# A change to a kernel

A Trainium2 kernel in raw Bass. Each change is traced through the code before it is run; then its result is given, and at the end why.

## The inputs

From the reference program:

~~~python
D_MODEL = 1024
BATCH = 1
SEQ = 256
DEPTH = 1
N_MEM = 256
D_MIX = D_MODEL
D_MLSTM = D_MIX // 2
N_MLSTM_HEADS = 4
MLSTM_HEAD_DIM = D_MLSTM // N_MLSTM_HEADS
MLSTM_CHUNK = 128
CONV_WIDTH = 5
D_GMLP = D_MIX - D_MLSTM
N_GMLP_GROUPS = 4
GMLP_GROUP_DIM = D_GMLP // N_GMLP_GROUPS
GMLP_CHUNK = 128
N_GATES = 4 * N_MLSTM_HEADS
PROJ_COLS = 4 * D_MLSTM + N_GATES + 2 * D_GMLP
N_XATTN_HEADS = 4
XATTN_HEAD_DIM = D_MODEL // N_XATTN_HEADS
N_EXPERT_GROUPS = 4
EXPERTS_PER_GROUP = 8
N_EXPERTS = N_EXPERT_GROUPS * EXPERTS_PER_GROUP
TOP_K_IN_GROUP = 2
D_EXPERT = D_MODEL // 2
MOE_BLOCK = 128
RMS_EPS = 1e-6
LN_EPS = 1e-5
NEG_INIT = -1e30
DEPTH_2 = 2
N_BRANCHES = 3
NORM_EPS = 1e-6
D_HYENA = 512
HYENA_EMB_DIM = 33
HYENA_FILTER_ORDER = 64
HYENA_FAST_DECAY_PCT = 0.3
HYENA_SLOW_DECAY_PCT = 1.5
HYENA_DECAY_TARGET = 1e-2
GLA_HEADS = 4
GLA_KEY_DIM = 512
GLA_VALUE_DIM = 512
GLA_HEAD_K = GLA_KEY_DIM // GLA_HEADS
GLA_HEAD_V = GLA_VALUE_DIM // GLA_HEADS
GLA_CHUNK = 64
def setup_inputs(seed=0):
    out = dict(first_inputs(seed))
    for name, value in second_inputs(seed + 1).items():
        if name != "x":
            out[name + "_2"] = value
    return out
def setup_inputs(seed=0):
    import zlib
    import numpy as np
    out = dict(_drawn_inputs(seed))
    spreads = {}
    factors = {'conv_b': 4.993, 'b_rg': 8.0, 'ln_v_b': 5.698}
    for name, (base, spread) in spreads.items():
        noise = np.random.default_rng([zlib.crc32(name.encode()), seed]).standard_normal(out[name].shape)
        drawn = base * np.exp(spread * noise) if base else spread * noise
        out[name] = jnp.asarray(drawn.astype(out[name].dtype))
    for name, factor in factors.items():
        out[name] = (out[name] * factor).astype(out[name].dtype)
    return out
~~~

## The kernel

This version passes the check below. Parts that the changes do not touch are left out, as marked.

~~~python
import math
from contextlib import ExitStack
import numpy as np
import concourse.bass as bass
from concourse import mybir
from concourse.alu_op_type import AluOpType as ALU
ACT = mybir.ActivationFunctionType
AX = mybir.AxisListType
F32 = mybir.dt.float32
F32R = mybir.dt.float32r
I32 = mybir.dt.int32
U32 = mybir.dt.uint32
# ... lines 13 to 15 left out
UNIT = 2048
NEG = -1e30
CAP = 64
NPAIR = 16
DFF = 2816
NFF = DFF // 128
class Lane:
    def __init__(self, name, sem):
        self.name, self.sem, self.count, self.ops, self.waited = name, sem, 0, [], {}
    def wait(self, *marks):
        for m in marks:
# ... lines 27 to 31 left out
            sem, value = m
            if self.waited.get(id(sem), 0) < value:
                self.waited[id(sem)] = value
                self.ops.append((lambda e, s=sem, v=value: e.wait_ge(s, v), None, 0))
    def run(self, op, *marks):
        self.wait(*marks)
        self.count += 1
        self.ops.append((op, self.sem, 1))
        return (self.sem, self.count)
# ... lines 41 to 45 left out
    def last(self):
        return (self.sem, self.count)
    def play(self, e):
        for op, sem, inc in self.ops:
            ins = op(e)
            if sem is not None:
                ins.then_inc(sem, inc)
class Flow:
    def __init__(self, sem):
        self.sem, self.count = sem, 0
    def start(self, lane, out, src, *marks):
        lane.wait(*marks)
        self.count += 16
        lane.ops.append((lambda e: e.dma_start(out, src), self.sem, 16))
        return (self.sem, self.count)
class Vec(Lane):
    def tt(self, out, a, b, op, *marks):
        return self.run(lambda e: e.tensor_tensor(out, a, b, op), *marks)
    def ts(self, out, a, s1, op0, s2, op1, *marks):
        if op1 is None:
            return self.run(lambda e: e.tensor_scalar(out, a, s1, None, op0), *marks)
        return self.run(lambda e: e.tensor_scalar(out, a, s1, s2, op0, op1), *marks)
    def stt(self, out, a, s, b, op0, op1, *marks):
        return self.run(lambda e: e.scalar_tensor_tensor(out=out, in0=a, scalar=s, in1=b, op0=op0, op1=op1), *marks)
    def copy(self, out, a, *marks):
        return self.run(lambda e: e.tensor_copy(out, a), *marks)
    def red(self, out, a, op, *marks):
        return self.run(lambda e: e.tensor_reduce(out, a, AX.X, op), *marks)
    def scan(self, out, a, b, init, op0, op1, *marks):
        return self.run(lambda e: e.tensor_tensor_scan(out, a, b, init, op0, op1), *marks)
    def recip(self, out, a, *marks):
        return self.run(lambda e: e.reciprocal(out, a), *marks)
    def fill(self, out, v, *marks):
        return self.run(lambda e: e.memset(out, v), *marks)
class Act(Lane):
    def fn(self, out, a, func, *marks, bias=0.0, scale=1.0, accum=None):
        def op(e):
            kw = {}
            if accum is not None:
                kw["accum_out"] = accum
            if func == ACT.Copy:
                return e.activation(out, a, func, scale=scale, **kw)
            return e.activation(out, a, func, bias=bias, scale=scale, **kw)
        return self.run(op, *marks)
    loaded = None
    def table(self, name):
        if name == self.loaded:
            return
        self.loaded = name
        self.raw(lambda e: e.preload_act_table_set(name))
class Pe(Lane):
    def mm(self, out, lhsT, rhs, start, stop, *marks, mark=False, pos=None, loose=False):
        def op(e):
            kw = {}
            if pos is not None:
                kw["tile_position"] = pos
            if loose:
                kw["skip_group_check"] = True
            return e.matmul(out, lhsT, rhs, start=start, stop=stop, **kw)
        if mark:
            return self.run(op, *marks)
        self.quiet(op, *marks)
        return None
    def tr(self, out, a, ident, *marks, mark=False):
        op = lambda e: e.transpose(out, a, ident)
        if mark:
            return self.run(op, *marks)
        self.quiet(op, *marks)
        return None
class Slot:
    def __init__(self, ap):
        self.ap, self.free = ap, []
class Turns:
    def __init__(self, slots):
        self.slots, self.at = slots, 0
    def take(self):
        s = self.slots[self.at % len(self.slots)]
        self.at += 1
        return s
class Weights:
    def __init__(self, sp, units):
        self.sp, self.units = sp, units
        self.slots, self.flows, self.idle = [], [], []
        self.home, self.ready, self.at, self.again = {}, {}, 0, []
    def add(self, ap, sem, home, *marks):
        i = len(self.slots)
        s = Slot(ap)
        s.free, s.home = list(marks), home
        self.slots.append(s)
        self.flows.append(Flow(sem))
        self.idle.append(i)
# ... lines 137 to 143 stand in the diff
            self.idle.remove(i)
            s = self.slots[i]
            self.home[self.at] = i
            self.ready[self.at] = self.flows[i].start(self.sp, s.ap[:, 0:src.shape[1]], src, s.free)
            self.at += 1
    def ap(self, u):
        return self.slots[self.home[u]].ap
    def release(self, u, *marks):
        i = self.home[u]
        self.slots[i].free = list(marks)
        if self.slots[i].home != "twice":
            self.idle.append(i)
        elif i not in self.again:
            self.again.append(i)
            self.idle.append(i)
        self.pump()
class Split:
    def __init__(self, w, act, vec, pieces, pairs):
        self.w, self.act, self.vec, self.pieces = w, act, vec, pieces
        self.pairs = pairs
        self.free = [[] for _ in pairs]
        self.marks, self.half, self.done_to, self.next = {}, [], 0, 0
        self.hold = len(pieces)
    def hi(self):
        g = self.next
        u, off, n, closes = self.pieces[g]
        hi, lo = self.pairs[g % len(self.pairs)]
        raw, busy = self.w.ap(u)[:, off:off + n], self.free[g % len(self.pairs)]
        a = self.act.fn(hi[:, 0:n], raw, ACT.Copy, self.w.ready[u], busy)
        self.half.append((g, hi[:, 0:n], lo[:, 0:n], raw, a, busy))
        self.next += 1
    def lo(self):
        g, hi, lo, raw, a, busy = self.half.pop(0)
        u, off, n, closes = self.pieces[g]
        d = self.vec.tt(lo, raw, hi.bitcast(F32), ALU.subtract, a, self.w.ready[u], busy)
        self.marks[g] = [a, d]
        if closes:
            self.w.release(u, d)
    def ahead(self, last):
        while self.next <= last and self.next < self.hold and self.next - len(self.pairs) < self.done_to:
            if self.half:
                self.lo()
            if self.pieces[self.next][0] not in self.w.ready:
                return
            self.hi()
    def fill(self, last):
        while self.next <= last and self.next - len(self.pairs) < self.done_to:
            n = self.next
            self.ahead(n)
            if self.next == n:
                break
        while self.half:
            self.lo()
    def get(self, g):
        self.ahead(g + len(self.pairs) - 1)
        while g not in self.marks:
            if not self.half:
                self.hi()
            self.lo()
        hi, lo = self.pairs[g % len(self.pairs)]
        return hi, lo, self.marks[g]
    def done(self, g, mark):
        self.free[g % len(self.pairs)] = [mark]
        self.done_to = g + 1
def vec_columns():
    names = [("g_mix", 8), ("g_mem", 8), ("g_xattn", 8), ("g_moe", 8), ("g_final", 8), ("g_both", 8), ("conv_w", 40),
             ("conv_b", 8), ("g_head", 4), ("gate_i", 1), ("gate_f", 1), ("means", 16)]
    for l in range(2):
        names += [(f"{n}{l}", c) for n, c in
                  (("mix_pre", 8), ("mix_post", 8), ("ffn_pre", 8), ("ffn_post", 8), ("hy_w", 36), ("hy_b", 12),
                   ("f_b1", 1), ("f_r1", 1), ("f_b2", 1), ("f_r2", 1), ("hy_bias", 4), ("gla_b", 8),
                   ("gla_n", 1), ("pool_s", 4), ("ff_w", 66), ("ff_b", 22))]
    at, cols = 0, {}
    for n, c in names:
        cols[n] = (at, c)
        at += c
    return cols, at
class Map:
    BASE = 16512
    def __init__(self, nc):
        self.nc, self.n = nc, 0
    def at(self, off, shape, dt=F32):
        self.n += 1
        size = int(np.prod(shape[1:])) * 4
        assert off % 32 == 0 and self.BASE + off + size <= 229344, (off, size)
        return self.nc.alloc_sbuf_tensor_at(f"m{self.n}", shape, dt, offset=self.BASE + off)
class Places:
    pass
KB = 1024
O_VEC = 0
O_ID = 2 * KB
O_X = 3584 + 512
O_HL = O_X + 8 * KB
NHL = 5
O_A = O_HL + NHL * 8 * KB
# ... lines 239 to 244 left out
def setup(kn, nc, d, out, ctx):
    kn.nc, kn.d, kn.out = nc, d, out
    sem = lambda n: ctx.enter_context(nc.semaphore(n))
    kn.pe = Pe("tensor", sem("s_pe"))
    kn.act = Act("scalar", sem("s_act"))
    kn.vec = Vec("vector", sem("s_vec"))
    kn.pool = Vec("gpsimd", sem("s_pool"))
    kn.sp = Lane("sync", sem("s_sp"))
    kn.sem = sem
    kn.nflow, kn.k_mark = 0, []
    m = kn.m = Map(nc)
    kn.ps = ctx.enter_context(nc.psum_tensor("ps", [128, 8, 512], F32))
    cols, n = vec_columns()
    kn.cols = cols
    kn.vecs = m.at(O_VEC, [128, n])
    kn.ident = m.at(O_ID, [128, 128])[:, :]
    mean = m.at(O_ID + 512, [128, 256])
    kn.mean, kn.headmean, kn.means = mean[:, 0:128], mean[:, 128:256], []
    for a, value in ((kn.mean, 1.0 / D), (kn.headmean, 1.0 / 128)):
        kn.means.append(kn.vec.fill(a, value))
    kn.x = m.at(O_X, [128, 8, T])
    kn.x_mark = [[] for _ in range(8)]
    kn.A_hi = m.at(O_A, [128, 8, T], F32R)
    kn.A_lo = m.at(O_A + 8 * KB, [128, 8, T], F32R)
    kn.A_free, kn.A_mark = [], [None] * 8
    sq = m.at(O_SQ, [128, 2, 2 * T])
    kn.sq = Turns([Slot(sq[:, i, :]) for i in range(2)])
    tm = m.at(O_TMP, [128, NTMP, T])
    kn.tmp = Turns([Slot(tm[:, i, :]) for i in range(NTMP)])
    rs = m.at(O_RS, [128, 2, T])
    kn.rs = Turns([Slot(rs[:, i, :]) for i in range(2)])
    kn.bank = [Slot(kn.ps[:, b, 0:256]) for b in range(8)]
    kn.hs_free, kn.sm_free, kn.w_free = [[], []], [], [[], []]
def dense_banks(kn, *banks):
    kn.dense = Turns([kn.bank[b] for b in banks])
def flow(kn):
    kn.nflow += 1
    return Flow(kn.sem(f"s_d{kn.nflow}"))
def load(kn, lane, out, src, *marks):
    return flow(kn).start(lane, out, src, *marks)
def v(kn, name, j=0, p=128):
    at, n = kn.cols[name]
    return kn.vecs[0:p, at + j:at + j + 1]
def ended(kn):
    return [l.last() for l in (kn.pe, kn.act, kn.vec, kn.pool) if l.count] + kn.k_mark
def squares(kn, x, mark, first, last, s_ps):
    q = kn.sq.take()
    a = kn.act.fn(q.ap[:, 0:T], x, ACT.Square, mark, q.free)
    w = kn.pe.mm(s_ps.ap, kn.mean, q.ap[:, 0:T], first, last, a, s_ps.free, kn.means, mark=True)
    q.free = [w]
    return w
def square2(kn, x2, marks, ring=None):
# ... lines 297 to 302 left out
def mean2(kn, sq, first, last, s_ps):
    q, a = sq
    for n in range(2):
        w = kn.pe.mm(s_ps.ap, kn.mean, q.ap[:, n * T:(n + 1) * T], first and n == 0, last and n == 1, a, s_ps.free,
                     kn.means, mark=True)
    q.free = [w]
# ... lines 309 to 317 left out
    s_ps.free = [a]
# ... lines 319 to 322 left out
def split_to(kn, hi, lo, src, free, *marks, scale=1.0):
    a = kn.act.fn(hi, src, ACT.Copy, free, *marks, scale=scale)
    if scale == 1.0:
        return [a, kn.vec.tt(lo, src, hi.bitcast(F32), ALU.subtract, a, free, *marks)]
    return [a, kn.vec.stt(lo, src, scale, hi.bitcast(F32), ALU.mult, ALU.subtract, a, free, *marks)]
def normed(kn, xs, marks, gain, r, r_mark, hi, lo, free, between={}):
# ... lines 329 to 331 left out
        t.free = [d]
        out.append([a, d])
    last = None
    for k in range(8):
# ... lines 336 to 338 left out
        if last:
            low(*last)
        last = (k, t, a)
        if k in between:
            between[k]()
    low(*last)
    r.free = [d]
    return out
def three(kn, out, w_hi, w_lo, x_hi, x_lo, first, last, marks, mark=False):
    kn.pe.mm(out, w_hi, x_hi, first, False, *marks)
    kn.pe.mm(out, w_hi, x_lo, False, False)
    return kn.pe.mm(out, w_lo, x_hi, False, last, mark=mark)
def fm_tile(kn, g, hi, lo, marks, order=range(8), out=None):
    w_hi, w_lo, wm = kn.split.get(g)
# ... lines 353 to 356 left out
    for i, k in enumerate(order):
        mk = three(kn, s.ap, w_hi[:, k, :], w_lo[:, k, :], hi[:, k, :], lo[:, k, :],
                        i == 0, i == len(order) - 1, [wm, marks[k], s.free], mark=i == len(order) - 1)
    kn.split.done(g, mk)
    return s, mk
def fm_group(kn, g, n, hi, lo, marks):
    tiles = []
    for i in range(n):
        w_hi, w_lo, wm = kn.split.get(g + i)
# ... lines 366 to 370 left out
    for i in range(n):
        kn.split.done(g + i, out[i][1])
    return out
def tok_tiles(kn, g, hi, lo, marks):
    ss = [kn.dense.take(), kn.dense.take()]
    out = []
    for half in range(2):
        w_hi, w_lo, wm = kn.split.get(g + half)
# ... lines 379 to 389 left out
        kn.split.done(g + half, mk)
# ... lines 391 to 398 left out
    kn.c1 = nxt([128, 4 * 128 + 64 + 32])
    kn.rows = nxt([128, 2 * 512 + 36])
    kn.w_s = nxt([128, 4, 128])
    kn.b_s = nxt([1, 4, 128])
    kn.w_r = nxt([128, 8, 36])
    o_m = o
    kn.M_hi, kn.M_lo = nxt([128, 8, T], F32R), nxt([128, 8, T], F32R)
    kn.so, kn.gu = nxt([128, 4, T]), nxt([128, 4, T])
    kn.gv = nxt([128, 2, 512])
    kn.vx = nxt([128, 2, 4, 130])
    kn.o_early, kn.o_late = o_m, o
    kn.qk = nxt([128, 8, T])
    kn.o_x = o
    kn.xk, kn.xv = nxt([128, 8, T]), nxt([128, 2, 1024])
    kn.memt = kn.m.at(o - 8 * KB, [128, 8, T])
    kn.rw = nxt([64, 5, T])
    kn.nm = nxt([64, 384])
    kn.rt = nxt([128, 4, 64])
    kn.wp = [nxt([128, 2, 768]) for _ in range(2)]
    kn.hs = [nxt([128, 2, 128]) for _ in range(2)]
    kn.sm = nxt([128, 64])
    kn.o_ring = o
    kn.tri, kn.ones = kn.c1[:, 0:128], kn.c1[:, 128:256]
    kn.neg_f, kn.neg_b = kn.c1[:, 256:384], kn.c1[:, 384:512]
    kn.iota, kn.iota_e = kn.c1[:, 512:576], kn.c1[:, 576:608]
def first_loads(kn):
    d, sp, w = kn.d, kn.sp, kn.w
    kn.x_mark = []
# ... lines 427 to 430 left out
    kn.v_mark = [load(kn, sp, kn.vecs[:], d["vec"])]
    w.pump(2)
    kn.c_mark = [load(kn, sp, kn.ident, d["ident"])]
    kn.c1_mark = [load(kn, sp, kn.c1[:], d["c1"])]
    w.pump(3)
    kn.mem_mark = load(kn, sp, kn.memt[:], d["mem"])
# ... lines 437 to 440 left out
def mixer(kn):
# ... lines 442 to 447 left out
    kn.split.ahead(0)
    r, rm = rstd(kn, s, w, 1e-6)
    A = (kn.A_hi, kn.A_lo)
    am = normed(kn, X, kn.x_mark, "g_mix", r, rm, *A, [],
                {2: kn.split.hi, 3: kn.split.lo, 4: kn.split.hi, 5: kn.split.lo})
    dense_banks(kn, 0, 1, 2, 3, 4, 5)
    one = vec.fill(kn.vx[:, :, :, 128:129], 1.0)
    kn.g = 0
# ... lines 456 to 463 left out
    def vx(u):
        for c, (s, mk) in enumerate(tok_tiles(kn, kn.g, *A, am)):
# ... lines 466 to 471 left out
    def gv(u):
        for c, (s, mk) in enumerate(tok_tiles(kn, kn.g, *A, am)):
# ... lines 474 to 479 left out
    kn.g = 3
# ... lines 481 to 485 left out
        s.free = [a]
        a = act.fn(t.ap, t.ap, ACT.Ln, a, bias=1.0)
        a = act.fn(kn.so[:, len(so_mark), :], t.ap, ACT.Exp, a, scale=-1.0)
        t.free = [a]
# ... lines 490 to 502 left out
    kn.m_marks = normed(kn, M, [kn.mem_mark] * 8, "g_mem", r, rm, kn.M_hi, kn.M_lo, [])
# ... lines 504 to 515 left out
        s.free = [a]
        gu_mark.append(a)
    kn.A_free = [mk]
# ... lines 519 to 545 left out
        kn.ms_mark = pe.mm(kn.bank[7].ap, kn.mean, q.ap[:, 0:T], j == 0, j == 7, q.free, kn.bank[7].free, mark=True)
        return kn.ms_mark
    residual_tiles(kn, *A, done, [4, 5, 6, 7, 0, 1, 2, 3], mean)
    kn.A_free = [pe.last()]
# ... lines 550 to 557 left out
        q.free = [take(j, q)]
# ... lines 559 to 564 left out
        s.free = [d]
        kn.x_mark[j] = d
        q = sq[j] = kn.sq.take()
        q.free = [kn.act.fn(q.ap[:, 0:T], kn.x[:, j, :], ACT.Square, d, q.free)]
# ... lines 569 to 578 left out
    s.free = [a, d]
# ... lines 580 to 582 left out
        t.free = th.free = [done[j]]
# ... lines 584 to 590 left out
    s.free = [a0, a1]
# ... lines 592 to 610 left out
def gate_columns(kn, rows):
    pe, act, vec = kn.pe, kn.act, kn.vec
    p = kn.ps[:, 7, 0:256].rearrange("p (a c) -> p a c", c=64)
    for i, k in enumerate(("r", "negm")):
        src, m0 = rows[k]
        for c in range(2):
            w = pe.tr(p[:, 2 * i + c, :], src[:, c * 128:(c + 1) * 128], kn.ident[0:64, 0:64], m0, kn.c_mark,
# ... lines 618 to 620 left out
    kn.bank[7].free = [b]
# ... lines 622 to 651 left out
    kn.bank[2].free = [d[-1]]
    return dict(P=P, d=d)
def read_out(kn, h, st, v_mark):
# ... lines 655 to 658 left out
    for c in range(2):
        parts = [[(0, c * 128)], [(0, 384), (1, 512)]] if c == 0 else [[(0, 128), (1, 256)], [(1, 640)]]
        for z, lst in enumerate(parts):
            for i, (j, o) in enumerate(lst):
# ... lines 663 to 679 left out
    sq.free = sc
    kn.bank[5].free = kn.bank[6].free = [e, a]
# ... lines 682 to 685 left out
    kn.sm_free = [e]
# ... lines 687 to 696 left out
    kn.bank[7].free = [d]
    mk = split_to(kn, kn.A_hi[:, h, :], kn.A_lo[:, h, :], t.ap, kn.A_free, d)
    t.free = mk
# ... lines 700 to 712 left out
    return kn.act.fn(rs, rs, ACT.Exp, a, scale=-0.5)
# ... lines 714 to 729 left out
    s.free = [d]
    mk = split_to(kn, kn.A_hi[:, 4 + i, :], kn.A_lo[:, 4 + i, :], t.ap, kn.A_free, d)
    t.free = mk
    return mk
def kv_place(kn, mem_read):
    kn.xk_mark, kn.xv_mark, kn.mem_read = [None] * 8, [[] for _ in range(4)], mem_read
# ... lines 736 to 738 left out
    s.free, kn.xk_mark[j] = [a], a
def kv_val(kn, u, later=False):
    tiles = tok_tiles(kn, kn.g, kn.M_hi, kn.M_lo, kn.m_marks)
    kn.g += 2
    def keep():
        for c, (s, mk) in enumerate(tiles):
# ... lines 745 to 748 left out
def xattn(kn, once):
# ... lines 750 to 756 left out
    at = lambda name: kn.vecs[:, kn.cols[name][0]:kn.cols[name][0] + 8]
# ... lines 758 to 761 left out
    kn.r_mark = [vec.ts(kn.w_r[:, k, :], kn.w_r[:, k, :], v(kn, "g_moe", k), ALU.mult, None, None, kn.c1_mark, kn.v_mark)
                 for k in range(8)]
    q, q_mark = kn.qk, []
    free = pe.last()
# ... lines 766 to 770 left out
        s.free = [a]
# ... lines 772 to 802 left out
        kn.bank[4].free = [d]
# ... lines 804 to 827 left out
    A_read = pe.last()
# ... lines 829 to 831 left out
    kn.ht_mark = []
# ... lines 833 to 849 left out
def place_moe(kn):
# ... lines 851 to 856 left out
    kn.ht_hi, kn.ht_lo = nxt([128, 2, 1024], F32R), nxt([128, 2, 1024], F32R)
    kn.xe = [m.at(O_A + 8 * KB * i, [128, 8, 256]) for i in range(2)]
    kn.y_hi, kn.y_lo = m.at(kn.o_late, [128, 1024], F32R), m.at(kn.o_late + 4 * KB, [128, 1024], F32R)
    kn.L = nxt([128, 2, 36])
    kn.rv = nxt([128, 8, 2, 32])
    kn.rs2 = nxt([128, 16, 2])
    kn.n_it = nxt([128, 1], I32)
    kn.pos, kn.wt = nxt([128, 2, 32]), nxt([128, 2, 32])
    kn.o_round = o
    kn.S = nxt([128, 2, 256], F32R)
    kn.ST = [nxt([128, 2, T], F32R) for _ in range(2)]
    kn.ws = [nxt([128, 4]) for _ in range(2)]
    kn.sg = nxt([128, 512])
    kn.he = nxt([128, 512])
    kn.heT = nxt([128, 4, 128])
    assert o <= kn.o_ring, (o, kn.o_ring)
def first_of(kn, out, vals, top, iota, eq, n, *marks):
    vec = kn.vec
    d = vec.tt(eq, vals, top, ALU.is_ge, *marks)
# ... lines 876 to 882 left out
def router(kn):
# ... lines 884 to 887 left out
    a = act.fn(r, mc, ACT.Ln, pe.last(), begin, bias=const(kn, 1e-6))
# ... lines 889 to 891 left out
    kn.bank[6].free = d
    kn.rt_mark = a
# ... lines 894 to 931 left out
    kn.wt_mark = vec.tt(kn.wt[:], V[4], V[5], ALU.add, d4, d5)
    d = vec.stt(kn.pos[:], p[:, 0:2, :], 1.0, A, ALU.add, ALU.mult, mk)
    kn.pos_mark = vec.ts(kn.pos[:], kn.pos[:], -1.0, ALU.add, None, None, d)
    t = kn.rs2[:, 14, :]
    d = vec.red(t[:, 0:1], p[:, 2, :], ALU.max, mk)
    kn.bank[6].free = [d]
# ... lines 938 to 944 left out
    kn.n_mark = vec.copy(kn.n_it[:], u[:, 0:1], d1)
def experts(kn, u0, side, rest, before_last):
# ... lines 947 to 951 left out
    free = dict(S=[], sg=[], he=[], heT=[], y=[])
    kn.turns = Turns([bk[6], bk[7]])
# ... lines 954 to 962 left out
    def gather(q, half):
        xe = kn.xe[q % 2]
        for b in (4, 5):
            for kk in range(2):
                k = 4 * half + 2 * (b - 4) + kk
                for c in range(2):
                    for i, ht in enumerate((kn.ht_hi, kn.ht_lo)):
# ... lines 970 to 973 left out
            src = ps[:, b, :].rearrange("p (k s) -> p k s", k=2)
            if b == 4:
                e = [act.fn(xe[:, k + n, :], src[:, n, :], ACT.Copy, mk, xe_free.get(q - 2, []), scale=v(kn, "g_moe", k + n))
                     for n in range(2)]
            else:
                at = kn.cols["g_moe"][0] + k
                g = kn.vecs[:, at:at + 2].unsqueeze(2).to_broadcast([128, 2, 256])
                e = [vec.tt(xe[:, k:k + 2, :], src, g, ALU.mult, mk, xe_free.get(q - 2, []))]
# ... lines 982 to 999 left out
        t.free = [a]
# ... lines 1001 to 1003 left out
        tw.free = d
# ... lines 1005 to 1036 left out
        t.free = [a]
# ... lines 1038 to 1088 left out
    for p in range(NPAIR):
# ... lines 1090 to 1092 left out
        ahead = p % 2 == 0 and p + 2 < NPAIR
# ... lines 1094 to 1106 left out
        if p == NPAIR - 1:
# ... lines 1108 to 1110 left out
    combine(NPAIR - 1, 0)
    combine(NPAIR - 1, 1)
def count_rounds(kn):
    kn.rounds, kn.reg = {}, {}
# ... lines 1115 to 1123 left out
def overflow(kn):
    ps, w2 = kn.ps, kn.d["w2"].rearrange("q u p w -> p q u w")
# ... lines 1126 to 1133 left out
    S, Sw, SwT, Sr = nxt([128, 2, 128], F32R), nxt([128, 2, 128]), nxt([128, T]), nxt([128, 1])
    sg, h, hT = nxt([128, 512]), nxt([128, 512]), nxt([128, 4, 128])
    xe, y = kn.m.at(O_A, [128, 8, 128]), kn.m.at(kn.o_late, [128, 1024])
    assert o <= kn.o_ring
    wb = kn.m.at(kn.o_early, [128, 4, UNIT])
    chain, fetched, over = kn.sem("s_chain"), kn.sem("s_fetched"), kn.sem("s_over")
# ... lines 1140 to 1150 left out
    step(P, *[mm(ps[:, 4 + k // 4, (k % 4) * 128:(k % 4) * 128 + 128], ht[:, c, k * 128:(k + 1) * 128], S[:, c, :],
                 c + i == 0, c + i == 2) for k in range(8) for c in range(2) for i, ht in enumerate((kn.ht_hi, kn.ht_lo))],
# ... lines 1153 to 1157 left out
    def fetch(a):
        step(Q, lambda e, q: e.dma_start(wb[:].unsqueeze(1), w2[:, bass.ds(q, 1), a:a + 4, :]))
# ... lines 1160 to 1186 left out
    def play(lane):
        def run(e):
            with kn.rounds[lane.name]:
                reg = kn.reg[lane.name]
                with e.If_ne(reg, 0):
                    for sem, value in begin:
                        e.wait_ge(sem, value)
                    if lane is V:
                        for i, op in enumerate(prelude):
                            op(e).then_inc(chain, 1)
                    base = len(prelude)
                    with e.Fori(0, reg) as r:
                        with e.Fori(0, NPAIR) as q:
                            fetches = 0
                            for i, (who, ops) in enumerate(steps):
# ... lines 1202 to 1205 left out
                                e.wait_ge(chain, (r * NPAIR + q) * n + (base + i))
                                if i and steps[i - 1][0] is Q:
                                    e.wait_ge(fetched, ((r * NPAIR + q) * 3 + fetches) * 16)
                                for j, op in enumerate(ops):
# ... lines 1210 to 1221 left out
def filter_steps(kn):
# ... lines 1223 to 1232 left out
    assert o <= kn.o_late
# ... lines 1234 to 1236 left out
    def loads(l):
        def run():
            begin = mk.get("w3", []) if l else [m for s in kn.w.slots if s.home == "twice" for m in s.free]
# ... lines 1240 to 1244 left out
    def sine(l, w, src, i, *marks):
        t = kn.turns.take()
        p = t.ap[0:64, :]
        m = pe.mm(p, w, src, True, True, list(marks), t.free, mark=True)
        e = vec.ts(t0[:], p, v(kn, f"f_b{i}{l}", 0, 64), ALU.add, v(kn, f"f_r{i}{l}", 0, 64), ALU.mult, m, mk.get("t", []))
        t.free = [e]
# ... lines 1251 to 1266 left out
    def time(l, c):
        def run():
            out = []
            for i, h in enumerate((hf, hb)):
# ... lines 1271 to 1283 left out
            if c:
                for s in stages.slots:
                    s.free = [e] + s.free
        return run
    def spectrum(l, i):
        src, first, rows = ((hp, 0, 128), (hp, 128, 128), (hb, 256, 128), (hb, 384, 128), (hp, 0, 128))[i]
        def run():
            t = kn.turns.take()
            p = ps[:, kn.bank.index(t), :]
            for c in range(2):
                m = pe.mm(p, F[:, c, first:first + 128], src[:, c, :], c == 0, c == 1, mk["hd", 0], mk["hd", 1], t.free,
# ... lines 1295 to 1322 left out
def place_second(kn):
# ... lines 1324 to 1329 left out
    kn.c2 = nxt([128, 2 * 128 + T + 64])
    kn.mask = kn.c2[:, 0:256].bitcast(U32).rearrange("p (j t) -> p j t", j=2)
    kn.reset, kn.edges = kn.c2[:, 256:512], kn.c2[:, 512:576].rearrange("p (g e) -> p g e", g=4)
    kn.F, kn.iF = nxt([128, 2, 512]), nxt([128, 4, T])
    kn.gw2, kn.pw = nxt([64, 2, 512]), nxt([128, 4, 128])
    kn.R, kn.r_row, kn.rcs = nxt([128, T]), nxt([128, T]), nxt([128, 3, 2])
    kn.rc = kn.rcs[:, 0, :]
    ok = o
    kn.K = nxt([128, 5, 512])
# ... lines 1339 to 1362 left out
    kn.sqx = Turns([kn.sq.slots[0], more[0], kn.sq.slots[1], more[1]])
# ... lines 1364 to 1379 left out
def conv3(kn, out, src, w, b, n, j, *marks):
    act, vec = kn.act, kn.vec
    t = lambda i: v(kn, w, n * i + j)
    a = act.fn(out, src, ACT.Identity, *marks, bias=v(kn, b, j), scale=t(1))
    def rest():
        d = vec.stt(out[:, 1:T], src[:, 0:T - 1], t(0), out[:, 1:T], ALU.mult, ALU.add, a)
        return vec.stt(out[:, 0:T - 1], src[:, 1:T], t(2), out[:, 0:T - 1], ALU.mult, ALU.add, d)
    return rest
def enter(kn, make, gain, outs, squares):
    act, vec = kn.act, kn.vec
    hi, lo, marks, tiles = kn.A_hi, kn.A_lo, [], []
    for i, (out, s, first) in enumerate(outs):
        w_hi, w_lo, wm = kn.split.get(kn.g + i)
# ... lines 1393 to 1406 left out
    kn.split.hold = len(kn.split.pieces)
    for k in range(8):
        make(k)
        if k == 4:
            kn.split.ahead(kn.g + len(outs))
        if k == 5:
            kn.split.fill(kn.g + len(outs))
# ... lines 1414 to 1417 left out
    for i, mk in enumerate(ends):
        kn.split.done(kn.g + i, mk)
    kn.g += len(ends)
    kn.split.ahead(kn.g + NHL - 1)
# ... lines 1422 to 1492 left out
def mix(kn, l, begin_with):
# ... lines 1494 to 1528 left out
    def val(u):
        for c, (s, mk) in enumerate(tok_tiles(kn, kn.g, *A)):
# ... lines 1531 to 1710 left out
    def branch(b, i, hi, lo, marks):
# ... lines 1712 to 1714 left out
        w_hi, w_lo, wm = kn.split.get(kn.g)
# ... lines 1716 to 1725 left out
        kn.split.done(kn.g, mk)
        kn.g += 1
        for n, (s, mk) in enumerate(tiles):
# ... lines 1729 to 1819 left out
    st["y"] = [pe.last()]
    for i in range(4):
        branch(2, i, kn.yh_hi, kn.yh_lo, hy_out)
    kn.A_free, kn.R_read = [pe.last()], ended(kn)
# ... lines 1824 to 1827 left out
    for slot in kn.sqx.slots:
# ... lines 1829 to 1845 left out
    for j, (b, half) in enumerate(places):
        s = Slot(ps[:, b, 256 * half:256 * half + 256])
        s.free = kn.bank[b].free
        if j == 6:
            kn.split.hold = min(kn.g + 5, len(kn.split.pieces))
            kn.split.fill(kn.g + 4)
# ... lines 1852 to 1859 left out
def ffn(kn, l, begin_with):
# ... lines 1861 to 1893 left out
    def parts(j):
        y, d = st[j]
        hi, lo = kn.fh[j % 4]
        ff[j] = split_to(kn, hi[:], lo[:], y.ap[:], fh_free[j % 4], d)
        y.free = ff[j]
    def rise(j):
        t = up.take()
        for n in range(2):
            s = Slot(half(t, n))
            s.free = t.free
            s, mk = fm_tile(kn, kn.g, kn.A_hi, kn.A_lo, am, out=s)
            kn.g += 1
            (convolve, gate)[n](j - 1)
        return t, mk
    def fall(js):
        ws = []
        for i, j in enumerate(js):
            w_hi, w_lo, wm = kn.split.get(kn.g + i)
            ws.append((j, w_hi, w_lo, wm, *kn.fh[j % 4]))
        for c in range(8):
            cs = slice(128 * c, 128 * c + 128)
            o = ps[:, 4 + c // 2, T * (c % 2):T * (c % 2) + T]
            for j, w_hi, w_lo, wm, hi, lo in ws:
                pe.mm(o, w_hi[:, cs], hi[:], j == 0 and c % 2 == 0, False, wm, ff[j], kn.bank[4 + c // 2].free, loose=True)
                pe.mm(o, w_hi[:, cs], lo[:], False, False, loose=True)
                mk = pe.mm(o, w_lo[:, cs], hi[:], False, j == NFF - 1, mark=True, loose=True)
            if j == NFF - 1:
                tiles.append((o, kn.bank[4 + c // 2], mk))
                if c >= 3 and c % 2:
                    mean(c - 3)
        for i, j in enumerate(js):
            kn.split.done(kn.g + i, mk)
            fh_free[j % 4] = [mk]
        kn.g += len(js)
    tiles = []
    pairs = []
    def mean(c):
        p = ps[:, 4 + c // 2, :].rearrange("p (k t) -> p k t", k=2)
        pairs.append(square2(kn, p, [tiles[c][2], tiles[c + 1][2]], kn.sqx))
        if c == 2:
            pairs[:] = [plus(kn, *pairs)]
        if c == 4:
            st["mean"] = up.take()
            mean2(kn, pairs[0], True, False, st["mean"])
        if c == 6:
            mean2(kn, pairs[1], False, False, st["mean"])
            return mean2(kn, pairs[2], False, True, st["mean"])
    read(0, t0, ends[1])
    convolve(0)
    read(1, t1, mk)
    gate(0)
    parts(0)
    for j in range(2, NFF):
        t, mk = rise(j)
        if j >= 3:
            fall([j - 3])
        parts(j - 1)
        read(j, t, mk)
    kn.A_free, kn.R_read = [mk], ended(kn)
    convolve(NFF - 1)
    fall([NFF - 3])
    gate(NFF - 1)
    parts(NFF - 1)
    act.table("natural_log_exp_and_others")
    kn.split.hold = min(kn.g + 5, len(kn.split.pieces))
    kn.split.fill(kn.g + 4)
    fall([NFF - 2, NFF - 1])
    w = mean(6)
    return tiles, st["mean"], w
def finish(kn, tiles, s, mark, post):
    r, rm = rstd(kn, s, mark, 1e-6)
    out = [flow(kn) for _ in range(4)]
    done = []
    for k in range(8):
        update(kn, tiles, k, post, r, rm)
        if k % 2:
            done.append(out[k // 2].start(kn.sp, kn.out[:, k - 1:k + 1, :], kn.x[:, k - 1:k + 1, :], kn.x_mark[k]))
    kn.sp.wait(done, kn.k_mark)
def run(kn):
    d, w3 = kn.d, kn.d["w3"]
# ... lines 1974 to 1981 stand in the diff
    place_first(kn)
    place_moe(kn)
    for i in range(5):
        w.add(kn.m.at(END - UNIT * 4 * (i + 1), [128, UNIT]), kn.sem(f"s_w{i}"), "top" if i < 4 else "fifth")
    assert kn.o_ring <= END - 5 * UNIT * 4, kn.o_ring + 5 * UNIT * 4 - END
    pairs = [(kn.m.at(O_HL + 2 * GRAN * 4 * i, [128, GRAN], F32R), kn.m.at(O_HL + 2 * GRAN * 4 * i + GRAN * 4, [128, GRAN], F32R))
             for i in range(NHL)]
    kn.split = Split(w, kn.act, kn.vec, pieces + morep, pairs)
    first_loads(kn)
    w.pump()
    mixer(kn)
    def once(n):
        for i in (2 - n, 3 - n):
            w.add(kn.m.at(kn.o_early + UNIT * 4 * i, [128, UNIT]), kn.sem(f"s_e{i}"), "twice", ended(kn))
        w.pump()
# ... lines 1997 to 2011 stand in the diff
    place_second(kn)
    kn.layer_flow, kn.A_free = [flow(kn) for _ in range(3)], [kn.pe.last()]
    half = mix(kn, 0, lambda outs: after_first(kn, outs))
    half = ffn(kn, 0, lambda outs, s: after_post(kn, *half, "mix_post0", "ffn_pre0", outs, s))
    half = mix(kn, 1, lambda outs: after_post(kn, *half, "ffn_post0", "mix_pre1", outs, kn.bank[4]))
    half = ffn(kn, 1, lambda outs, s: after_post(kn, *half, "mix_post1", "ffn_pre1", outs, s))
    finish(kn, *half, "ffn_post1")
def program(nc, d, out):
    ctx = ExitStack()
    with ctx:
        k = Places()
        setup(k, nc, d, out, ctx)
        run(k)
        block = ctx.enter_context(nc.Block())
        block.sync(k.sp.play)
        block.scalar(k.act.play)
        block.vector(k.vec.play)
        block.gpsimd(k.pool.play)
        block.tensor(k.pe.play)
def columns_of(a):
    return np.ascontiguousarray(a.reshape(-1, 128).T)
def feature_major(a):
    return np.ascontiguousarray(a.T.reshape(8, 128, T).transpose(1, 0, 2))
def unit_fm(w):
    n = w.shape[1] // 128
    return w.reshape(8, 128, n, 128).transpose(1, 2, 0, 3).reshape(128, n * GRAN)
def unit_tok(w):
    return w.reshape(-1, 128, w.shape[1]).transpose(1, 0, 2).reshape(128, -1)
def pad64(a, b):
    z = np.zeros((a.shape[0], 64), a.dtype)
    z[:, 0:a.shape[1]] = a
    z[:, 32:32 + b.shape[1]] = b
    return z
def shape_constants():
    p = np.arange(128)
    eye = np.eye(128, dtype=np.float32)
    before = (p[:, None] < p[None, :])
    c1 = np.concatenate([before, np.ones((128, 128)), np.where(p[:, None] > p[None, :], NEG, 0.0),
                         np.where(before, NEG, 0.0), np.broadcast_to(np.arange(64), (128, 64)),
                         np.broadcast_to(np.arange(32), (128, 32))], 1).astype(np.float32)
    t, f = np.arange(T)[:, None], np.arange(T)[None, :]
    ang = 2 * np.pi * ((t * f) % 512) / 512
    sign = 1.0 - 2.0 * (np.arange(T) % 2)
    im = -np.sin(ang)
    im[:, 0] = sign
    dft = np.concatenate([np.cos(ang), im], 1)
    ire, iim = 2 * np.cos(ang.T) / 512, -2 * np.sin(ang.T) / 512
    ire[0] = 1.0 / 512
    iim[0] = sign / 512
    rows = lambda a: np.ascontiguousarray(a.reshape(-1, 128, a.shape[1]).transpose(1, 0, 2), np.float32)
    f32 = np.float32
    tp = np.linspace(0.0, 1.0, T, dtype=f32)[:, None]
    w = (2.0 * math.pi * np.arange(T, dtype=f32)[:, None] / T).astype(f32)
    band = np.linspace(1e-4, 15, 16, dtype=f32)[None, :]
    zf = np.concatenate([tp, np.cos(band * w), -np.sin(band * w)], -1).astype(f32)
    lo, hi = math.log(1e-2) / 1.5, math.log(1e-2) / 0.3
    decay = np.exp(-tp * np.abs(np.linspace(lo, hi, 512, dtype=f32))).astype(f32)
    mask = (p[:, None] <= p[None, :]).astype(f32)
    reset = np.ones(T, f32)
    reset[128] = 0
    inv = []
    pos = np.concatenate([np.arange(8), np.arange(T - 8, T)])
    for wd in (2, 4, 8, 16):
        h = wd // 2
        inv.append(1.0 / (np.minimum(pos + h, T) - np.maximum(pos - h, 0)).astype(f32))
    c2 = np.concatenate([mask, mask, np.broadcast_to(reset, (128, T)),
                         np.broadcast_to(np.concatenate(inv), (128, 64))], 1).astype(f32)
    return dict(ident=eye, c1=c1, c2=c2, dft=rows(dft), idft=rows(np.concatenate([ire, iim])), decay=rows(decay),
                zfeat=np.ascontiguousarray(zf.T))
def pack(i):
    o = shape_constants()
    o["x"], o["mem"] = feature_major(i["x"][0]), feature_major(i["mem"][0])
    cols, n = vec_columns()
    vec = np.zeros((128, n), np.float32)
    def put(name, a):
        vec[0:a.shape[0], cols[name][0]:cols[name][0] + a.shape[1]] = a
    for name in ("g_mix", "g_xattn", "g_moe", "g_mem"):
        put(name, columns_of(i[name][0]))
    put("g_final", columns_of(i["g_final"]))
    put("conv_w", columns_of(i["conv_w"][0, :, 0, :]))
# ... lines 2092 to 2141 left out
    o["w2"] = np.stack(pairs).reshape(NPAIR, 12, 128, UNIT)
    return o
def units_of(parts):
    return np.concatenate([np.ascontiguousarray(p[:, a:a + UNIT]).reshape(-1) for p in parts for a in range(0, p.shape[1], UNIT)])
def first_units(w1):
    sizes = [1024] + [2048] * 32
    units, pieces, at = [], [], 0
    for u, n in enumerate(sizes):
        units.append((w1[at:at + 128 * n].rearrange("(p w) -> p w", w=n), ("top", "fifth")))
# ... lines 2151 to 2153 left out
    return units, pieces
# ... lines 2155 to 2184 left out
def second_units(w3, u0):
    mix = [1024] + [2048] * 16 + [2048, 1024] * 12 + [2048] * 4
    units, pieces, at = [], [], 0
    for l in range(2):
        for n in mix:
            u = u0 + len(units)
            units.append((w3[at:at + 128 * n].rearrange("(p w) -> p w", w=n), ("top",)))
            at += 128 * n
            pieces += [(u, off, GRAN, off + GRAN >= n) for off in range(0, n, GRAN)]
        first = u0 + len(units)
        where = {what: first + k for k, what in enumerate(FF_ORDER)}
        for what in FF_ORDER:
            units.append((w3[at:at + 128 * UNIT].rearrange("(p w) -> p w", w=UNIT), ("top",)))
            at += 128 * UNIT
# ... lines 2199 to 2203 left out
    return units, pieces
def kernel(**inputs):
# ... lines 2206 to 2209 left out
    d = {k: nc.dram_tensor(f"in_{k}", a.shape, F32, kind="ExternalInput").ap() for k, a in arrays.items()}
    out = nc.dram_tensor("out", (128, 8, T), F32, kind="ExternalOutput").ap()
# ... lines 2212 to 2214 left out
~~~

## The check

Each version is built for the chip and then run in the instruction-level simulator with its race detector on. The run must end, and the outputs must be finite and agree with the reference within bounds. A version can fail by a data race, a semaphore race, a deadlock, NaN or inf, wrong values, a read of memory that it has not written, or a refusal by the build. The simulator fills memory that was never written with NaN and refuses most reads of bytes that still belong to an earlier tile.

## Change 1, to the kernel above

~~~diff
--- before.py
+++ after.py
@@ -137,7 +137,7 @@
     def pump(self, last=1 << 30):
         while self.at < min(len(self.units), last):
             src, kinds = self.units[self.at]
-            pick = [i for k in kinds for i in self.idle if self.slots[i].home == k]
+            pick = [i for i in self.idle if self.slots[i].home in kinds]
             if not pick:
                 return
             i = pick[0]
@@ -1974,8 +1974,8 @@
     kn.kd = kn.nc.dram_tensor("filters", [2, 5, 128, 512], F32, kind="Internal").ap()
     units, pieces = first_units(d["w1"])
     n1 = len(units)
-    units += [(d["w2"][p, u], ("twice", "split", "last", "fifth", "top")) for p in range(NPAIR) for u in range(12)]
-    units[-4:] = [(src, kinds[2:]) for src, kinds in units[-4:]]
+    kinds = [("top", "fifth", "twice", "split", "late")] * (12 * NPAIR - 9) + [("top", "fifth")] * 5 + [("late",)] * 4
+    units += [(d["w2"][i // 12, i % 12], kind) for i, kind in enumerate(kinds)]
     more, morep = second_units(w3, len(units))
     units += more
     w = kn.w = Weights(kn.sp, units)
@@ -1997,15 +1997,17 @@
     once(0)
     xattn(kn, once)
     for i in range(NHL):
-        w.add(kn.m.at(O_HL + UNIT * 4 * i, [128, UNIT]), kn.sem(f"s_h{i}"), "split" if i < 3 else "last", kn.split.free[i])
+        w.add(kn.m.at(O_HL + UNIT * 4 * i, [128, UNIT]), kn.sem(f"s_h{i}"), "late" if i else "split", kn.split.free[i])
     w.pump()
     rest = router(kn)
     next(rest)
     def split_first():
         kn.split.free = [w.slots[len(w.slots) - NHL + i].free for i in range(NHL)]
+        assert kn.g % NHL == 0
         kn.split.hold = kn.g + 1
         kn.split.fill(kn.g)
     experts(kn, n1, filter_steps(kn), lambda: next(rest, None), split_first)
+    kn.split.free[1:] = [w.slots[len(w.slots) - NHL + i].free for i in range(1, NHL)]
     kn.split.hold = kn.g + 3
     kn.split.fill(kn.g + 2)
     overflow(kn)
~~~

### Trace

1. The diff, hunk by hunk.
 - `pump`: `pick` now lists idle slots in idle order instead of by kind priority.
 - `run`: kinds of the w2 units. Nine units at the end get special homes, and "last" disappears from the tuples.
 - The five slots at `O_HL + UNIT * 4 * i`: slot 0 is "split", slots 1 to 4 are "late" (formerly three "split", two "last").
 - `split_first`: an assert on `kn.g % NHL`.
 - After `experts`: `kn.split.free[1:]` is rewritten from the free marks of slots 1 to 4.

2. Count of kinds: `12 * NPAIR - 9` = 183, plus 5, plus 4, is 192 = 16 × 12. `i // 12, i % 12` gives the same sources in the same order. `("late",)` is a tuple, so `in kinds` tests membership, and `("top",)` in `second_units` does too.

3. Does the new pick move a "twice" slot's second use past `loads(0)`, which reads their `s.free`? For a w1 head, kinds are top/fifth, and an idle top is taken by the `pump` inside `release`. Two twice slots may sit idle behind it, but no top sits with them. When w2 starts, idle holds the twice slots in order, as the old priority gave. The HL slots are added 0 to 4 and picked 0 to 4 in both versions. From there until w2 unit 182 is placed, each release puts at most one slot in idle and it is refilled at once. Placement up to w2 unit 182 is therefore unchanged; closed.

4. Rotation. Nine slots (4 top, fifth, 4 twice) take w2 units 0..8, HL takes 9..13. Second turn: 14..22 and 23..27. Twice slots then stay out (`elif i not in self.again`). If releases follow unit order, top/fifth take 28..32, HL 33..37, and so on by ten: HL 173..177, top/fifth 178..182.

5. The tail. Release of 173..177 idles HL 0..4; unit 183 wants top/fifth and blocks the head. Release of 178 starts 183, and release of 182 starts 187. The same `pump` then places 188..191 in idle late slots 1..4. Could a unit be asked for before it is in `home`, a KeyError in the build? Unit 183 needs 178, in pair 14 (168..179); unit 187 needs 182, five units earlier in pair 15. A group of four (180..183, then 184..187) is served. The lines in `experts` that take and release units are left out, so a wider group or delayed release cannot be excluded. The printed lines show no such group.

6. Can the new order make a cycle of waits on the sync queue? `Flow.start` waits only on marks already returned by earlier recorded ops, and each lane plays in recorded order. Every wait on a mark thus points backward in one global recording, and these waits by themselves allow no cycle. Each slot keeps its own semaphore and is reloaded only after consumers that waited for its previous load, so two loads do not share a count in flight. The Trainium skill's DMA page asks for exactly one semaphore per in-flight slot.

7. The assert. Sizes 1024 and 32 × 2048 give 1 + 64 = 65 granules of 1024. Projection has 24 + 1 gate, output 8, cross attention 32: 65. `kn.g` is 65 after `xattn`, and 65 % 5 = 0, so it holds and piece 65 uses pair 0.

8. Does `split_first` write pair 0 over a live weight? Pair 0 spans `O_HL` to +8 KiB, which is HL slot 0. No unit from 183 on accepts "split", so its last tenant is at most 182 (173 in the rotation). The passing version let units up to 187 sit there and needed them released at this call. With `hold = kn.g + 1`, `fill` touches only pair 0, while late slots 1..4 may still hold 188..191. This closes on the hold.

9. Pairs 1 to 4. `split_first` copied marks before 188..191 were consumed, so those are stale. The new line after `experts` replaces them before `fill(kn.g + 2)` writes pairs 1 and 2. Pairs 3 and 4 get fresh marks for `enter` also. `w.slots[len(w.slots) - NHL + i]` still names HL slots, since nothing printed adds a slot between. Pair 0's list is kept, correctly: piece 65 has no consumer yet.

10. Is w3's first unit available for piece 65? It wants "top"; tops holding 183..187 are released before the last four units. If it is not ready, `ahead` returns and `fill` breaks without error. Its release puts a top back for the next w3 unit. Late slots receive nothing after 191.

11. Weighing. No new memory, bank or operand appears. The riskiest access is the split writing pairs 1 to 4 where units 188..191 lay, closed by `kn.split.free[1:] = ...` together with the hold of one piece. What remains is the unseen release order in `experts`, which could end the build in a KeyError. The 5 + 4 tail matches the slot counts exactly. A pass is forecast.

Verdict before the run: it passes the check (chance of passing: 83 in 100).

### Result

The version passed the check.

## Why change 1 passed

A near version failed with a data race:

~~~text
RaceCondition: Single-core race (core 0)
WRITE(m58_106) without proper synchronization with prior op READ(m72_120) which is PE instruction #3202, but this WRITE is only synchronized with PE instructions through #3193.
Prior Instruction I-11016 :  PE Matmult wait:S[s_h0]>=288 out=[dt.float32@ps_set+1024:[[4096, 64], [1, 512]]] in=[dt.float32@m72_120_set:[[2048, 128], [1, 512]], dt.float32@m52_100_set:[[512, 128], [1, 64]]] start_tensor_calc=True stop_tensor_calc=False tile_size=(128, 64) tile_position=(0, 0) 
[cut]
~~~

From that version to this one:

~~~diff
--- before.py
+++ after.py
@@ -1975,6 +1975,5 @@
     units, pieces = first_units(d["w1"])
     n1 = len(units)
-    kinds = [("top", "fifth", "twice", "split", "last")] * (12 * NPAIR - 9)
-    kinds += [("top", "fifth")] * 5 + [("split",)] * 2 + [("last",)] * 2
+    kinds = [("top", "fifth", "twice", "split", "late")] * (12 * NPAIR - 9) + [("top", "fifth")] * 5 + [("late",)] * 4
     units += [(d["w2"][i // 12, i % 12], kind) for i, kind in enumerate(kinds)]
     more, morep = second_units(w3, len(units))
@@ -1999,5 +1998,5 @@
     xattn(kn, once)
     for i in range(NHL):
-        w.add(kn.m.at(O_HL + UNIT * 4 * i, [128, UNIT]), kn.sem(f"s_h{i}"), "split" if i < 3 else "last", kn.split.free[i])
+        w.add(kn.m.at(O_HL + UNIT * 4 * i, [128, UNIT]), kn.sem(f"s_h{i}"), "late" if i else "split", kn.split.free[i])
     w.pump()
     rest = router(kn)
@@ -2005,7 +2004,9 @@
     def split_first():
         kn.split.free = [w.slots[len(w.slots) - NHL + i].free for i in range(NHL)]
+        assert kn.g % NHL == 0
         kn.split.hold = kn.g + 1
         kn.split.fill(kn.g)
     experts(kn, n1, filter_steps(kn), lambda: next(rest, None), split_first)
+    kn.split.free[1:] = [w.slots[len(w.slots) - NHL + i].free for i in range(1, NHL)]
     kn.split.hold = kn.g + 3
     kn.split.fill(kn.g + 2)
~~~

The tightest place is `split_first`. It snapshots the `free` marks of the five slots that share memory with the split pairs, then `kn.split.fill(kn.g)` writes one pair while the last w2 units are still to be read. `release` assigns a new list, so a snapshot taken too early stays stale.

In this version the last nine w2 units are `("top", "fifth")` or `("late",)`. Slot 0, the only "split" home, gets none of them. Its marks are final, and `kn.split.hold = kn.g + 1` limits the fill to pair 0. Pairs 1 to 4 also get snapshot marks in `split_first`, but these are replaced after `experts`, through `kn.split.free[1:] = ...`, before anything is written there.

The near version gave two late units `("split",)`, and slots 0 to 2 were "split", so unit 188 went into slot 0. The message shows this: the matmul waits on `s_h0` at 288, which is 18 loads of 16. Units 9 and 23, 33, ..., 173 make 17, and 188 is the eighteenth. The write to `m58_106` (by map count likely pair 0's `hi`) was ordered only through PE #3193, before read #3202 of `m72_120`.

The rule comes from the code and the message: a write over a slot must be ordered after its last reader, here by waiting for that reader's mark.

On a chip. No chip run of this version is shown, and a pass in the simulator leaves that open.

The trace in hindsight. The forecast was right. Steps 8 and 9 decided it: slot 0 has no tenant after 182, the hold allows one piece, and slots 1 to 4 are re-read after `experts`. 

The rotation in step 4 is borne out by the near run: 17 loads of slot 0 through unit 173, then one more, gives 288. The pass settles the KeyError doubt of step 5, which rested on left-out lines of `experts`, and the assert of step 7, whose value of 65 for `kn.g` was inferred from partly printed code. The assert alone shows only divisibility by 5.

Step 8's remark on what the earlier kernel needed released also leans on left-out lines.

To carry over. When buffers are handed from one ring to another that overlays them, list the last tenant of each slot, and check that its release mark is read after that tenant's release and before the first overwrite. A snapshot of a list that `release` replaces does not follow later tenants.
